# A change to a kernel

A Trainium2 kernel in Tile. Each change is traced through the code before it is run; then its result is given, and at the end why.

## The inputs

From the reference program:

~~~python
D_MODEL = 1024
BATCH = 1
SEQ = 512
DEPTH = 1
ML_HEADS = 4
ML_HEAD_DIM = 128
ML_WIDTH = ML_HEADS * ML_HEAD_DIM
ML_CHUNK = 128
CONV_WIDTH = 4
ATT_Q_HEADS = 8
ATT_KV_HEADS = 2
ATT_HEAD_DIM = 64
ATT_WIDTH = ATT_Q_HEADS * ATT_HEAD_DIM
ATT_KV_WIDTH = ATT_KV_HEADS * ATT_HEAD_DIM
WINDOW = 128
ROPE_THETA = 10000.0
D_MIX = ML_WIDTH + ATT_WIDTH
COL_SIZES = (2 * ML_WIDTH, ML_WIDTH, ML_WIDTH, ML_HEADS, ML_HEADS, ATT_WIDTH, ATT_KV_WIDTH, ATT_KV_WIDTH)
SPLIT_POINTS = tuple(sum(COL_SIZES[:i + 1]) for i in range(len(COL_SIZES) - 1))
D_IN_PROJ = sum(COL_SIZES)
N_GROUPS = 4
EXPERTS_PER_GROUP = 8
N_EXPERTS = N_GROUPS * EXPERTS_PER_GROUP
TOP_K_INNER = 2
D_EXPERT = 256
LN_EPS = 1e-5
ALPHA = (2.0 * DEPTH) ** 0.25
BETA = (8.0 * DEPTH) ** -0.25
kernel_name = "hymba_mlstm_swa_hiermoe_deepnorm"
~~~

The reference program's inputs, by name, type and shape:

~~~text
x: float32 [1, 512, 1024]
w_in: float32 [1, 1024, 2824]
conv_w: float32 [1, 4, 1024]
conv_b: float32 [1, 1024]
mlstm_gate_bias: float32 [1, 2, 4]
mlstm_norm_w: float32 [1, 512]
attn_sinks: float32 [1, 8]
w_out: float32 [1, 1024, 1024]
ln1_w: float32 [1, 1024]
ln1_b: float32 [1, 1024]
w_group_router: float32 [1, 1024, 4]
b_group_router: float32 [1, 4]
w_expert_router: float32 [1, 1024, 32]
b_expert_router: float32 [1, 32]
w_exp_gate: float32 [1, 32, 1024, 256]
w_exp_up: float32 [1, 32, 1024, 256]
w_exp_down: float32 [1, 32, 256, 1024]
ln2_w: float32 [1, 1024]
ln2_b: float32 [1, 1024]
~~~

## The kernel

This version passes the check below. Parts that the changes do not touch are left out, as marked.

~~~python
from itertools import chain
import numpy as np
import concourse.bass as bass
import concourse.tile as tile
from concourse import mybir
from concourse._compat import with_exitstack
from concourse.masks import make_identity
F32 = mybir.dt.float32
F32R = mybir.dt.float32r
BF16 = mybir.dt.bfloat16
F16 = mybir.dt.float16
I32 = mybir.dt.int32
U32 = mybir.dt.uint32
AF = mybir.ActivationFunctionType
OP = mybir.AluOpType
AX = mybir.AxisListType
ENG = mybir.EngineType
T = 512
DM = 1024
NCH = 4
P = 128
DIN = 2824
NE = 32
DE = 256
CAP = 64
NBLK = 48
ALPHA = 2.0 ** 0.25
EPS = 1e-5
BIG = 200000.0
SLOT = 1056
N0, NM, NF, NR = 10, 15, 4, 10
FRONT = {"xc", "rows", "kT", "zt", "conv", "og", "st", "x1"}
XPAIRS = 1
NV = 2
def ap_of(src, offset, dims):
    return bass.AP(tensor=src.tensor, offset=src.offset + offset, ap=dims)
@with_exitstack
def layer_kernel(ctx, tc, x, w_in, conv_w, conv_b, gate_bias, norm_w, sinks, w_out, ln1_w, ln1_b,
# ... lines 39 to 41 left out
    V, A, G, TE, SP = nc.vector, nc.scalar, nc.gpsimd, nc.tensor, nc.sync
    C = ctx.enter_context(tc.tile_pool(name="consts", bufs=1))
    W = ctx.enter_context(tc.tile_pool(name="small", bufs=2))
    PS = ctx.enter_context(tc.tile_pool(name="psum", bufs=1, space=bass.MemoryType.PSUM))
    DR = ctx.enter_context(tc.tile_pool(name="dram", bufs=1, space=bass.MemoryType.DRAM))
    ctx.enter_context(tc.manual_schedule(engines={ENG.SP}))
    pools = {}
    def open_pool(key, n, size, side):
        cm = tc.tile_pool(name=key, bufs=n, side=side, reuse_waits="tile")
        pools[key] = (cm, cm.__enter__(), size)
    def close_pool(key):
        pools.pop(key)[0].__exit__(None, None, None)
    def slot(name, dt=F32, pool=None):
        _, p_, n = pools[pool or ("front" if name in FRONT else "mix")]
        return p_.tile([P, n], dt, tag="s", name=name)
    free = []
    def open_ring(key, n, side):
        open_pool(key, n, DM, side)
        free.extend([key] * n)
    def rslot(name, dt=F32):
        key = free.pop(0)
        return slot(name, dt, key)[:, :DM], key
# ... lines 64 to 68 left out
    def bank(name, n=512, tag="m"):
        return PS.tile([P, n], F32, tag=tag, name=name, bufs={"m": 4, "t": 2, "pj": 2}[tag])
    def show(name, ap):
        if dbg is not None and name in dbg:
            SP.dma_start(dbg[name], ap)
# ... lines 74 to 76 left out
    yd = DR.tile([2 * T, DM], F32, name="yd")
    COLS = [(2048, 264), (2312, 256), (2568, 256)] + [(256 * i, 256) for i in range(8)]
    raws = {}
    def load_w(i):
        c0, n = COLS[i]
        r = []
        for h in range(2):
            t = slot("wraw", pool="wr")[:, :4 * n].rearrange("p (j n) -> p j n", j=4)
            SP.dma_start(t, ap_of(win, h * 512 * DIN + c0, [[DIN, P], [P * DIN, 4], [1, n]]))
            r.append(t)
        raws[i] = r
# ... lines 88 to 94 left out
    ident = C.tile([P, P], F32, name="ident")
    make_identity(nc, ident)
    def bload(t, src, n):
        G.dma_start(t, ap_of(src, 0, [[0, P], [1, n]]))
        return t
    gbias = bload(C.tile([P, 8], F32, name="gbias"), gate_bias, 8)
    def par(*steps):
        steps = list(steps)
        while steps:
            for g in list(steps):
                if next(g, True):
                    steps.remove(g)
    def split(hi, lo, src, eng=V):
        A.activation(hi, src, AF.Copy)
        eng.tensor_tensor(lo, src, hi, op=OP.subtract)
    def mm3(o, lh, ll, rh, rl, start, stop):
        TE.matmul(o, lh, rh, start=start, stop=False)
        TE.matmul(o, ll, rh, start=False, stop=False)
        TE.matmul(o, lh, rl, start=False, stop=stop)
    def rsqrt(o, v, n):
        G.tensor_scalar(o, v, EPS, None, op0=OP.add)
        G.tensor_tensor(o, o, mhalf[:, 0:n], op=OP.pow)
    def ln_apply(xin, st, w, b, xo):
        mv = W.tile([P, 2], F32, name="lnmv")
        V.bn_aggr(mv, st)
        rs = W.tile([P, 1], F32, name="lnrs")
        rsqrt(rs, mv[:, 1:2], 1)
        for h in range(2):
            hs = slice(h * 512, (h + 1) * 512)
            V.scalar_tensor_tensor(xin[:, hs], xin[:, hs], mv[:, 0:1], w[:, hs], op0=OP.subtract,
                                   op1=OP.mult)
            V.scalar_tensor_tensor(xo[:, hs], xin[:, hs], rs, b[:, hs], op0=OP.mult, op1=OP.add)
    xh = [slot("xh", F32R, "xt").rearrange("p (j n) -> p j n", j=2) for _ in range(4)]
    xl = [slot("xl", F32R, "xt").rearrange("p (j n) -> p j n", j=2) for _ in range(4)]
    def x_t(c):
        for g in range(2):
            p_ = bank("xt", tag="t").rearrange("p (j n) -> p j n", j=4)
            for j in range(4):
                k = g * 4 + j
                TE.transpose(p_[:, j], xc[c][:, k * P:(k + 1) * P], ident)
            for h in range(2):
                q = g * 2 + h
                split(xh[q][:, :, c * P:(c + 1) * P], xl[q][:, :, c * P:(c + 1) * P],
                      p_[:, 2 * h:2 * h + 2])
    ws = {}
    def split_w(i):
        raw = raws.pop(i)
        n = COLS[i][1]
        r = []
        for h in range(2):
            hi = slot("wh", F32R, "wr")[:, :4 * n].rearrange("p (j n) -> p j n", j=4)
            lo = slot("wl", F32R, "wr")[:, :4 * n].rearrange("p (j n) -> p j n", j=4)
            split(hi, lo, raw[h])
            r.append((hi, lo))
        ws[i] = r
    def xs_mm(o, i, c):
        for j in range(8):
            hi, lo = ws[i][j // 4]
            cs = slice(c * P, (c + 1) * P)
            mm3(o, xh[j // 2][:, j % 2, cs], xl[j // 2][:, j % 2, cs], hi[:, j % 4], lo[:, j % 4],
                j == 0, j == 7)
# ... lines 156 to 159 left out
    gates = C.tile([P, NCH, 8], F32, name="gates")
    def unit_att(i, c):
        n = COLS[i][1]
        off = [0, 264, 520][i]
        p_ = bank("pj", tag="pj")
        xs_mm(p_[:, :n], i, c)
        if i == 0:
# ... lines 167 to 169 left out
        elif i == 1:
            A.copy(tq[c][:, off:off + n], p_[:, :n])
        else:
            A.copy(tq[c][:, off:648], p_[:, :648 - off])
            A.copy(av[:, c], p_[:, 648 - off:n])
    qk = []
    def qk_of(m):
        return qk[m // 2][:, m % 2]
    def unit_qk(m):
        i, half = 3 + m // 2, m % 2
        if not half:
            qk.append(slot("qk")[:, :DM].rearrange("p (j n) -> p j n", j=2))
        p_ = bank("pj", tag="pj")
        for j in range(8):
            hi, lo = ws[i][j // 4]
# ... lines 185 to 188 left out
        acc, th = cv[:, 0:T], cv[:, T:2 * T]
        A.activation(acc, p_, AF.Identity, bias=cb[:, m:m + 1], scale=cw[:, 3, m:m + 1])
        for j in range(3):
            s = 3 - j
            V.scalar_tensor_tensor(acc[:, s:], p_[:, :T - s], cw[:, j, m:m + 1], acc[:, s:],
                                   op0=OP.mult, op1=OP.add)
        A.activation(th, acc, AF.Tanh, scale=0.5)
        V.scalar_tensor_tensor(qk_of(m), th, 1.0, acc, op0=OP.add, op1=OP.mult)
    va, og = [], []
    def unit_v(i, h):
        hf = i - 7
        if not hf:
            va.append(slot("va")[:, :2 * 516].rearrange("p (c h d) -> p c h d", c=2, h=4))
            V.memset(va[h][:, :, :, 128:129], 1.0)
        p_ = bank("pj", tag="pj").rearrange("p (c n) -> p c n", c=2)
        for a in range(2):
            xs_mm(p_[:, a], i, 2 * h + a)
        A.copy(va[h][:, :, 2 * hf:2 * hf + 2, 0:128], p_.rearrange("p c (h d) -> p c h d", h=2))
    def unit_o(i, h):
        hf = i - 9
        if not hf:
            og.append(slot("og")[:, :DM].rearrange("p (c n) -> p c n", c=2))
        hs = slice(hf * 256, (hf + 1) * 256)
        p_ = bank("pj", tag="pj").rearrange("p (c n) -> p c n", c=2)
        for a in range(2):
            xs_mm(p_[:, a], i, 2 * h + a)
        A.activation(og[h][:, :, hs], p_, AF.Tanh, scale=0.5)
        V.scalar_tensor_tensor(og[h][:, :, hs], og[h][:, :, hs], 1.0,
                               nw[:, None, hs].to_broadcast([P, 2, 256]), op0=OP.add, op1=OP.mult)
    kT = slot("kT")[:, :DM].rearrange("p (v n) -> p v n", v=2)
    attT = []
# ... lines 220 to 242 left out
    def att_t(c):
        s = rq[c]
        if c % 2 == 0:
            attT.append(slot("attT")[:, :DM].rearrange("p (c g n) -> p c g n", c=2, g=4))
        p_ = bank("qt", tag="t").rearrange("p (j n) -> p j n", j=4)
        for j in range(4):
            TE.transpose(p_[:, j], s[:, j * P:(j + 1) * P], ident)
        A.copy(attT[c // 2][:, c % 2], p_)
        p2 = bank("kt", tag="t").rearrange("p (j n) -> p j n", j=4)
        for v in range(2):
            TE.transpose(p2[:, v], s[:, 512 + v * P:512 + (v + 1) * P], ident)
        A.copy(kT[:, :, c * P:(c + 1) * P], p2[:, 0:2])
    def att_s(c, v):
        if v == 0:
            pr[c] = slot("pr")[:, :DM].rearrange("p (h n) -> p h n", h=8)
            den[c] = W.tile([P, 5, 8], F32, name="den")
# ... lines 259 to 261 left out
        for a in range(2):
            for b in range(2):
                h = 4 * v + 2 * a + b
                rows = slice(64 * b, 64 * b + 64)
                o = pe[b][:, a] if c else pe[b][:, a, 1]
                TE.matmul(o, attT[c // 2][rows, c % 2, h // 2], kT[rows, v, k0:(c + 1) * P], start=True, stop=True)
        smv = sm.rearrange("p (a b) n -> p b a n", b=2)
        for b in range(2):
            if c:
                A.copy(smv[:, b], pe[b][:, :, 0])
            else:
                G.memset(smv[:, b], -1e30)
        for b in range(2):
            V.copy_predicated(smv[:, b], ktri[:, None].to_broadcast([P, 2, P]), pe[b][:, :, 1])
        d = den[c]
        hs = slice(4 * v, 4 * v + 4)
# ... lines 278 to 281 left out
        for h in range(4 * v, 4 * v + 4):
            A.activation(pr[c][:, h], pr[c][:, h], AF.Exp, bias=d[:, 2, h:h + 1], scale=0.125,
                         accum_out=d[:, 4, h:h + 1])
        A.activation(d[:, 3, hs], d[:, 3, hs], AF.Exp)
        V.tensor_add(d[:, 4, hs], d[:, 4, hs], d[:, 3, hs])
        V.reciprocal(d[:, 4, hs], d[:, 4, hs])
        for h in range(4 * v, 4 * v + 4):
            A.activation(pr[c][:, h], pr[c][:, h], AF.Copy, scale=d[:, 4, h:h + 1])
    pT = {}
    def att_p(c, v):
        p_ = bank("pt", tag="t").rearrange("p (h n) -> p h n", h=4)
        for h in range(4):
            TE.transpose(p_[:, h], pr[c][:, 4 * v + h], ident)
        t = slot("pT")[:, :DM].rearrange("p (t h n) -> p t h n", t=2, h=4)
        pT[c, v] = t
        V.tensor_mul(t[:, 1], p_, triu[:, None].to_broadcast([P, 4, P]))
        if c:
            V.tensor_mul(t[:, 0], p_, kprev[:, None].to_broadcast([P, 4, P]))
    def att_o(c):
        p_ = bank("av")
        for t in ((0, 1) if c else (1,)):
            for v in range(2):
                TE.matmul(p_[64 * v:64 * v + 64], av[:, c - 1 + t, 64 * v:64 * v + 64],
                          pT[c, v][:, t].rearrange("p h n -> p (h n)"),
                          start=(t == 0 or c == 0), stop=(t == 1))
        A.copy(attT[c // 2][:, c % 2], p_.rearrange("p (g n) -> p g n", g=4))
# ... lines 308 to 313 left out
    mcol = C.tile([P, 4], F32, name="mcol")
    tok = C.tile([P, 4, NCH, 4], F32, name="tok")
    dec = C.tile([P, NCH, 4], F32, name="dec")
    V.memset(mcol, 0.0)
    def gates_lf():
        f = gates[:, :, 4:8]
        u = W.tile([P, NCH, 4], F32, name="glf")
        V.scalar_tensor_tensor(u, f, -1.0, f, op0=OP.mult, op1=OP.min)
        A.activation(u, u, AF.Exp)
        A.activation(u, u, AF.Ln, bias=1.0)
        V.scalar_tensor_tensor(lfp[:, :, 0:4], f, 0.0, u, op0=OP.min, op1=OP.subtract)
        V.tensor_copy(ip[:, :, 0:4], gates[:, :, 0:4])
    def gates_rows():
        l2 = lfp.rearrange("p c h -> p (c h)")
        p_ = bank("gr", tag="t")
        TE.matmul(p_[:, 0:P], l2, triu, start=True, stop=True)
        TE.matmul(p_[:, P:2 * P], ip.rearrange("p c h -> p (c h)"), ident, start=True, stop=False)
        TE.matmul(p_[:, P:2 * P], l2, ntriu, start=False, stop=True)
        ab, ta = row[0], row[1]
        V.tensor_copy(ab, p_[:, 0:P])
# ... lines 334 to 336 left out
        for c in range(NCH - 1):
            r = slice(32 * c, 32 * c + 4)
            V.scalar_tensor_tensor(mcol[32 * c + 32:32 * c + 36, 0:1], cm[r, P - 1:P], mcol[r, 0:1],
                                   ab[r, P - 1:P], op0=OP.max, op1=OP.add)
        V.tensor_scalar(cm, cm, mcol[:, 0:1], None, op0=OP.max)
        V.tensor_scalar(mcol[:, 1:2], cm[:, P - 1:P], -1.0, None, op0=OP.mult)
        V.tensor_tensor(ab, ab, cm, op=OP.add)
        A.activation(row[3], cm, AF.Exp, bias=mcol[:, 0:1], scale=-1.0)
        A.activation(row[4], ab, AF.Exp, scale=-1.0)
        A.activation(row[5], ta, AF.Exp, bias=mcol[:, 1:2])
        A.activation(mcol[:, 2:3], mcol[:, 0:1], AF.Exp, bias=mcol[:, 1:2])
        V.tensor_scalar(cm, cm, -1.0, None, op0=OP.mult)
    def gates_tok():
        p_ = bank("gt", tag="t").rearrange("p (q n) -> p q n", q=4)
        for q, r in enumerate((1, 3, 4, 5)):
            TE.transpose(p_[:, q], row[r], ident)
        V.tensor_copy(tok, p_.rearrange("p q (c h) -> p q c h", c=NCH)[:, :, :, 0:4])
        V.tensor_scalar(tok[:, 3], tok[:, 3], 0.25 * 128.0 ** -0.5, None, op0=OP.mult)
        p2 = bank("gd", tag="t")
        TE.matmul(p2[:, 0:P], mcol[:, 2:3].to_broadcast([P, P]), ident, start=True, stop=True)
        V.tensor_copy(dec, p2[:, 0:P].rearrange("p (c h) -> p c h", c=NCH)[:, :, 0:4])
    st = {}
    hml = {}
    def ml_w(c):
        p_ = bank("mw").rearrange("p (h n) -> p h n", h=4)
        TE.matmul(p_, identb, negm[:, None].to_broadcast([P, 4, P]), start=True, stop=False)
        for h in range(4):
            r = 32 * c + h
            TE.matmul(p_[:, h], ident[:, r:r + 1].to_broadcast([P, P]), row[2], start=False, stop=h == 3)
        st[c] = slot("st")[:, :DM].rearrange("p (t h n) -> p t h n", t=2, h=4)
        for h in range(4):
            A.activation(st[c][:, 0, h], p_[:, h], AF.Exp, bias=tok[:, 0, c, h:h + 1])
    def ml_s(c):
        p_ = bank("ms").rearrange("p (h n) -> p h n", h=4)
        cs = slice(c * P, (c + 1) * P)
        for h in range(4):
            TE.matmul(p_[:, h], qk_of(4 + h)[:, cs], qk_of(h)[:, cs], start=True, stop=True)
        V.scalar_tensor_tensor(st[c][:, 0], p_, 0.25 * 128.0 ** -0.5, st[c][:, 0], op0=OP.mult,
                               op1=OP.mult)
        if c < NCH - 1:
            p2 = bank("mk", tag="t").rearrange("p (h n) -> p h n", h=4)
            for h in range(4):
                TE.transpose(p2[:, h], qk_of(4 + h)[:, cs], ident)
            for h in range(4):
                A.activation(st[c][:, 1, h], p2[:, h], AF.Copy, scale=tok[:, 3, c, h:h + 1])
    def ml_n(c):
        cs = slice(c * P, (c + 1) * P)
# ... lines 384 to 388 left out
        sm = W.tile([P, 4, 4], F32, name="mls")
        for g in range(2):
            pi = bank("ni")[:, 0:258].rearrange("p (h d) -> p h d", h=2)
            for a in range(2):
                h = 2 * g + a
                TE.matmul(pi[:, a], st[c][:, 0, h], vc[:, h], start=True, stop=True)
            if c:
                pc = bank("nc")[:, 0:258].rearrange("p (h d) -> p h d", h=2)
                for a in range(2):
                    h = 2 * g + a
                    TE.matmul(pc[:, a], qk_of(h)[:, cs], cst[:, h], start=True, stop=True)
                for a in range(2):
                    h = 2 * g + a
                    A.activation(num[:, h], pc[:, a], AF.Copy, scale=tok[:, 1, c, h:h + 1])
                V.tensor_add(num[:, 2 * g:2 * g + 2], num[:, 2 * g:2 * g + 2], pi)
            else:
                A.copy(num[:, 2 * g:2 * g + 2], pi)
        V.scalar_tensor_tensor(sm[:, 0], num[:, :, 128], -1.0, num[:, :, 128], op0=OP.mult, op1=OP.max)
# ... lines 407 to 409 left out
        bs = W.tile([P, 4, 6], F32, name="mlb")
        mv = W.tile([P, 4, 2], F32, name="mlmv")
# ... lines 412 to 418 left out
    def ml_g(c):
        hc = hml[c // 2][:, c % 2].rearrange("p h d -> p (h d)")
        V.tensor_mul(hc, hc, og[c // 2][:, c % 2])
    def ml_c(c):
        vc = va[c // 2][:, c % 2]
        for g in range(2):
            pu = bank("nu")[:, 0:258].rearrange("p (h d) -> p h d", h=2)
            for a in range(2):
                h = 2 * g + a
                TE.matmul(pu[:, a], st[c][:, 1, h], vc[:, h], start=True, stop=True)
            for a in range(2):
                h = 2 * g + a
                if c:
                    V.scalar_tensor_tensor(cst[:, h], cst[:, h], dec[:, c, h:h + 1], pu[:, a],
                                           op0=OP.mult, op1=OP.add)
                else:
                    V.tensor_copy(cst[:, h], pu[:, a])
    def part(e, i):
        src = (w_gate, w_up, w_down)[i // 2][0]
        a = src[e] if isinstance(e, int) else src[bass.ds(e, 1)].rearrange("o k n -> (o k) n")
        a = a.rearrange("(p j) n -> p j n", p=P)
        return a[:, i - 4] if i >= 4 else a[:, 4 * (i % 2):4 * (i % 2) + 4]
    def load_part(e, i):
        t, key = rslot("we")
        keys.append(key)
        if i < 4:
            t = t.rearrange("p (j n) -> p j n", j=4)
        SP.dma_start(t, part(e, i))
        return t
    keys = []
    def release(p, down):
        free.extend(keys[12 * p + 8:12 * p + 12] if down else keys[12 * p:12 * p + 8])
    loads = [(p, i, b) for p in range(16) for i in range(6) for b in range(2)]
    pairs = {p: ([], []) for p in range(16)}
    def prefetch(n):
        while loads and n > 0:
            p, i, b = loads.pop(0)
            pairs[p][b].append(load_part(2 * p + b, i))
            n -= 1
    def load_pair(es):
        r = ([], [])
        for i in range(6):
            for b in range(2):
                r[b].append(load_part(es[b], i))
        return r
    def need(i):
        if i not in raws:
            load_w(i)
        split_w(i)
    with tc.manual_schedule(engines={ENG.PE, ENG.DVE, ENG.Activation}):
        x_t(0)
        need(0)
# ... lines 471 to 475 left out
    identb = C.tile([P, P], BF16, name="identb")
    G.tensor_copy(identb, ident)
    onesb = C.tile([P, P], BF16, name="onesb")
    G.memset(onesb, 1.0)
    def tri(name, mult, op, dt=F32, val=1.0, fill=0.0):
        t = C.tile([P, P], F32, name=name) if dt == F32 else W.tile([P, P], F32, name="trif", bufs=1)
        G.memset(t, val)
        G.affine_select(t, t, pattern=[[mult, P]], compare_op=op, fill=fill, base=0,
                        channel_multiplier=-mult)
        if dt == F32:
            return t
        u = C.tile([P, P], dt, name=name)
        G.tensor_copy(u, t)
        return u
    sink = bload(C.tile([P, 8], F32, name="sink"), sinks, 8)
# ... lines 491 to 495 left out
    cw = C.tile([P, 4, 8], F32, name="cw")
    for j in range(4):
        G.dma_start(cw[:, j], ap_of(conv_w, j * DM, [[1, P], [P, 8]]))
    cb = C.tile([P, 8], F32, name="cb")
# ... lines 500 to 504 left out
    ntriu = C.tile([P, P], F32, name="ntriu")
    G.tensor_scalar(ntriu, triu, -1.0, None, op0=OP.mult)
    kprev = C.tile([P, P], F32, name="kprev")
    G.tensor_scalar(kprev, triu, -1.0, 1.0, op0=OP.mult, op1=OP.add)
    nw = bload(csn[:, 512:1024], norm_w, 512)
    G.tensor_scalar(nw, nw, 0.5, None, op0=OP.mult)
    rw = C.tile([P, 8, 36], F32, name="rw")
    G.dma_start(rw[:, :, 0:4], ap_of(w_gr, 0, [[4, P], [4 * P, 8], [1, 4]]))
    G.dma_start(rw[:, :, 4:36], ap_of(w_er, 0, [[32, P], [32 * P, 8], [1, 32]]))
    rb = C.tile([P, 36], F32, name="rb")
    G.dma_start(rb[:, 0:4], ap_of(b_gr, 0, [[0, P], [1, 4]]))
    G.dma_start(rb[:, 4:36], ap_of(b_er, 0, [[0, P], [1, 32]]))
    mhalf = C.tile([P, 4], F32, name="mhalf")
    G.memset(mhalf, -0.5)
    iot = C.tile([P, 2 * P], F32, name="iot")
    G.iota(iot, pattern=[[1, 2 * P]], base=0, channel_multiplier=0, allow_small_or_imprecise_dtypes=True)
    iot64 = C.tile([P, 7], F32, name="iot64")
    G.iota(iot64, pattern=[[64, 7]], base=64, channel_multiplier=0, allow_small_or_imprecise_dtypes=True)
    destc = C.tile([P, NCH, 2], F32, name="destc")
    G.iota(destc, pattern=[[P, NCH], [T, 2]], base=1, channel_multiplier=1,
           allow_small_or_imprecise_dtypes=True)
    zt = slot("zt")[:, :DM]
    G.memset(zt, 0.0)
# ... lines 528 to 554 left out
    for u, (i, f, a) in enumerate(units):
        if 3 <= u < 11:
            SP.dma_start(yd[(u - 3) * P:(u - 2) * P], zt)
        if i not in ws:
            need(i)
        f(*a)
        for t in fill.pop(u, []):
            t[0](*t[1:])
    assert not fill
    prefetch(N0)
    wo = w_out[0]
    wos = {}
    def load_wo(kt):
        t = slot("wo", pool="wr")[:, :DM]
        if kt < 4:
            SP.dma_start(t, wo[kt * P:(kt + 1) * P])
        else:
            for v in range(2):
                SP.dma_start(t[64 * v:64 * v + 64], ap_of(wo, (512 + v * 256 + (kt - 4) * 64) * DM,
                                                          [[DM, 64], [1, DM]]))
        pool = "wr" if kt >= 4 else "xt"
        hi = slot("woh", F32R, pool)[:, :DM]
        lo = slot("wol", F32R, pool)[:, :DM]
        split(hi, lo, t, V if kt >= 4 else G)
        wos[kt] = (hi, lo)
    x1, x1h, x1l, amh, mlm, pys = [], [], [], {}, {}, {}
    def pair_of(d, c, name):
        if c // 2 not in d:
            d[c // 2] = [slot(name, F32R)[:, :DM].rearrange("p (c k n) -> p c k n", c=2, k=4)
                         for _ in range(2)]
        return [t[:, c % 2] for t in d[c // 2]]
    def att_split(c):
        hi, lo = pair_of(amh, c, "ams")
        split(hi, lo, attT[c // 2][:, c % 2])
    def ml_split(c):
        p_ = bank("mt", tag="t").rearrange("p (h n) -> p h n", h=4)
        for h in range(4):
            TE.transpose(p_[:, h], hml[c // 2][:, c % 2, h], ident)
        hi, lo = pair_of(mlm, c, "mls")
        split(hi, lo, p_)
    def out_mm(c, att, halves=(0, 1)):
        hi, lo = pair_of(amh if att else mlm, c, "")
        if att:
            pys[c] = [bank("py", tag="pj" if c == 2 else "m") for _ in range(2)]
        for h in halves:
            hs = slice(h * 512, (h + 1) * 512)
            for k in range(4):
                wh, wl = wos[4 * att + k]
                mm3(pys[c][h], hi[:, k], lo[:, k], wh[:, hs], wl[:, hs], bool(att) and k == 0,
                    not att and k == 3)
    def vec(name, src, t=None):
        t = slot(name)[:, :DM] if t is None else t
        SP.dma_start(t, ap_of(src, 0, [[0, P], [1, DM]]))
        return t
    ohs = C.tile([P, NCH, NE], BF16, name="ohs")
    rsc = slot("rsc")
    oh = rsc[:, 768:1024].rearrange("p (c k e) -> p c k e", c=NCH, k=2)
    rank = C.tile([P, NCH, 2], F32, name="rank")
    idf = C.tile([P, NCH, 2], F32, name="idf")
    cola = C.tile([P, NCH, 2], F32, name="cola")
    cwt = C.tile([P, NCH, 2], F32, name="cwt")
    gl8s = [C.tile([P, 8], F32, name=f"gl8{i}") for i in range(NCH)]
# ... lines 617 to 619 left out
    def norm_a(c, halves=(0, 1)):
        xc_ = x1[c]
        if c not in n1:
            n1[c] = (W.tile([P, 2, 6], F32, name="lnst"), W.tile([P, 4], F32, name="lnmv"))
        s6, mv = n1[c]
        for h in halves:
            hs = slice(h * 512, (h + 1) * 512)
            V.scalar_tensor_tensor(xc_[:, hs], xc_[:, hs], ALPHA, pys[c][h], op0=OP.mult, op1=OP.add)
            V.bn_stats(s6[:, h], xc_[:, hs])
        if 1 in halves:
            V.bn_aggr(mv[:, 0:2], s6)
            rsqrt(mv[:, 2:3], mv[:, 1:2], 1)
    def norm_b(c):
# ... lines 633 to 636 left out
        for h in range(2):
            hs = slice(h * 512, (h + 1) * 512)
            if c < NV:
                A.activation(xc_[:, hs], xc_[:, hs], AF.Identity, bias=mv[:, 3:4], scale=mv[:, 2:3])
                G.tensor_mul(xc_[:, hs], xc_[:, hs], l1w[:, hs])
                G.tensor_add(xc_[:, hs], xc_[:, hs], l1b[:, hs])
            else:
                V.scalar_tensor_tensor(xc_[:, hs], xc_[:, hs], mv[:, 0:1], l1w[:, hs], op0=OP.subtract,
                                       op1=OP.mult)
                yield
                V.scalar_tensor_tensor(xc_[:, hs], xc_[:, hs], mv[:, 2:3], l1b[:, hs], op0=OP.mult,
                                       op1=OP.add)
                yield
        show(f"x1{c}", xc_)
    def x1_split(c):
        v = x1[c].rearrange("p (q j) -> p j q", j=8)
        x1h.append(slot("x1h", F32R)[:, :DM].rearrange("p (j q) -> p j q", j=8))
        x1l.append(slot("x1l", F32R)[:, :DM].rearrange("p (j q) -> p j q", j=8))
        split(x1h[c], x1l[c], v, G)
    xts = {}
    def route_t(c):
        xt = slot("x1T")[:, :DM].rearrange("p (j n) -> p j n", j=8)
        xts[c] = xt
        for g in range(2):
            p_ = bank("rt", tag="t").rearrange("p (j n) -> p j n", j=4)
            for j in range(4):
                k = 4 * g + j
                TE.transpose(p_[:, j], x1[c][:, k * P:(k + 1) * P], ident)
            A.copy(xt[:, 4 * g:4 * g + 4], p_)
    pls = {}
    def route_m(c):
        pls[c] = bank("lg")
        for j in range(8):
            TE.matmul(pls[c][:, 0:36], xts[c][:, j], rw[:, j], start=j == 0, stop=j == 7)
    rds = {}
    def route_d(c):
        lg = W.tile([P, 36], F32, name="lg", bufs=4)
# ... lines 674 to 678 left out
        gm = W.tile([P, 8], F32, name="gm", bufs=4)
        gi = W.tile([P, 8], U32, name="gi")
# ... lines 681 to 684 left out
        r = W.tile([P, 12], F32, name="rr", bufs=4)
        V.tensor_copy(r[:, 3:4], gi[:, 0:1])
        yield
        og_ = W.tile([P, 4], F32, name="ohg")
# ... lines 689 to 693 left out
        ev = W.tile([P, 8], F32, name="ev", bufs=4)
        ix = W.tile([P, 8], U32, name="ix")
# ... lines 696 to 707 left out
    def route_w(c):
# ... lines 709 to 711 left out
        ex = W.tile([P, 4], F32, name="rex")
# ... lines 713 to 717 left out
        yield
        V.tensor_scalar(r[:, 9:10], r[:, 8:9], 1.0, None, op0=OP.add)
        yield
        V.reciprocal(r[:, 9:10], r[:, 9:10])
# ... lines 722 to 728 left out
    def route_r(c):
        pk = bank("rk")
        TE.matmul(pk[:, 0:NE], stril, ohs[:, c], start=True, stop=c == 0)
        for b in range(c):
            TE.matmul(pk[:, 0:NE], onesb, ohs[:, b], start=False, stop=b == c - 1)
        t2 = W.tile([P, 2, NE], F32, name="rkt")
        V.tensor_mul(t2, oh[:, c], pk[:, None, 0:NE].to_broadcast([P, 2, NE]))
        yield
        V.tensor_reduce(rank[:, c], t2, axis=AX.X, op=OP.add)
        yield
        V.scalar_tensor_tensor(cola[:, c], idf[:, c], float(CAP), rank[:, c], op0=OP.mult, op1=OP.add)
        yield
        u = W.tile([P, 2], F32, name="over")
# ... lines 742 to 745 left out
    def hot_tiles():
        return slot("ohr", F32R)[:, :DM].rearrange("p (c s) -> p c s", c=NCH)
    def hot(o, c, col):
        V.tensor_scalar(o[:, c], iot, col[:, 0:1], None, op0=OP.is_equal)
        yield
        V.scalar_tensor_tensor(o[:, c], iot, col[:, 1:2], o[:, c].bitcast(F32), op0=OP.is_equal, op1=OP.add)
        yield
    def pick(p_, j2, o, c, g, n=2):
        for s, w in enumerate((x1h, x1l)):
            TE.matmul(p_[:, j2, 0:P * n], w[c][:, 2 * g + j2], o[:, c, 0:P * n], start=c == 0 and s == 0 and j2 == 0,
                      stop=c == NCH - 1 and s == 1 and j2 == 1)
    def pick_out(xs, p_, g, n=2):
        d = xs[g // 2][:, 2 * (g % 2):2 * (g % 2) + 2, 0:P * n]
        if g % 2:
            V.tensor_copy(d, p_[:, :, 0:P * n])
        else:
            A.copy(d, p_[:, :, 0:P * n])
    def xs_tiles():
        return [slot("xs")[:, :DM].rearrange("p (j n) -> p j n", j=4) for _ in range(2)]
    def hots(p):
        o, steps = hots_of(p)
        par(steps)
        return o
    def hots_of(p):
        ts = hot_tiles()
        def steps():
            t = W.tile([P, 8], F32, name="pcol")
            V.tensor_scalar(t, cola.rearrange("p c k -> p (c k)") if p < 16 else q[:, 6], -float(P * p),
                            None, op0=OP.add)
            yield
            for c in range(NCH):
                yield from hot(ts, c, t[:, 2 * c:2 * c + 2])
        return ts, steps()
    def pairs_x(o, n):
        xs = xs_tiles()
        for g in range(4):
            p_ = bank("xp", tag="t").rearrange("p (j n) -> p j n", j=2)
            for j in range(2):
                for c in range(NCH):
                    pick(p_, j, o, c, g, n)
            pick_out(xs, p_, g, n)
        return xs
    oh0 = None
    def first_hot(c):
        nonlocal oh0
        if c == 0:
            oh0 = hot_tiles()
        return hot(oh0, c, cola[:, c])
    xp0 = []
    def first_pick(c):
        if c == 0:
            xp0.extend(bank("xp", tag=t).rearrange("p (j n) -> p j n", j=2) for t in ("pj", "pj", "m", "m"))
        for g in range(4):
            for j in range(2):
                pick(xp0[g], j, oh0, c, g)
    NP = 16 + XPAIRS
    def pair_gu(xs, b, wa, wb):
        pg = bank("pg")
        for u in range(2):
            for j in range(8):
                for ab, w in enumerate((wa, wb)):
                    TE.matmul(pg[64 * ab:64 * ab + 64, 256 * u:256 * u + 256],
                              xs[j // 4][:, j % 4, P * b + 64 * ab:P * b + 64 * ab + 64], w[2 * u + j // 4][:, j % 4],
                              start=j == 0, stop=j == 7)
        return pg
    def pair_h(pg):
        h = W.tile([P, DE], F32, name="hid")
        A.activation(h, pg[:, 0:256], AF.Silu)
        V.tensor_mul(h, h, pg[:, 256:512])
        return h
    def dn_t(h):
        ph = bank("ph", tag="t")[:, 0:256].rearrange("p (j n) -> p j n", j=2)
        hv = h.rearrange("p (q j) -> p j q", j=2)
        for j in range(2):
            TE.transpose(ph[:, j], hv[:, j], ident)
        ht = W.tile([P, DE], F32, name="ht").rearrange("p (j n) -> p j n", j=2)
        V.tensor_copy(ht, ph)
        return ht
    def dn_mm(ht, wt):
        py = [bank("yo"), bank("yo")]
        for j in range(2):
            for ab in range(2):
                w = wt(ab, 4 + j)
                for u in range(2):
                    TE.matmul(py[u][64 * ab:64 * ab + 64], ht[:, j, 64 * ab:64 * ab + 64],
                              w[:, 512 * u:512 * u + 512], start=j == 0, stop=j == 1)
        return py
    def put(ys, si):
        G.indirect_dma_start(out=yd[:, :], out_offset=bass.IndirectOffsetOnAxis(ap=si, axis=0),
                             in_=ys, in_offset=None, bounds_check=2 * T - 1, oob_is_err=False)
    def scaled(py, cs, ys=None):
        ys = slot("ys")[:, :DM] if ys is None else ys
        A.activation(ys[:, 0:512], py[0], AF.Copy, scale=cs)
        V.tensor_scalar(ys[:, 512:1024], py[1], cs, None, op0=OP.mult)
        return ys
    def finish(py, si, cs, ys=None):
        put(scaled(py, cs, ys), si)
    def held(*w):
        return lambda ab, i: w[ab][i]
    q = C.tile([P, 7, 8], F32, name="slq")
    rk8 = rank.rearrange("p c k -> p (c k)")
    id8 = idf.rearrange("p c k -> p (c k)")
    idxs = C.tile([P, NBLK // 2], I32, name="idxs")
    eid = C.tile([1, 16], I32, name="eid")
    more = C.tile([1, 2], I32, name="more")
    xcn = C.tile([NE, 10], F32, name="xcn")
    xi = C.tile([P, NE], F32, name="xi")
    xb = C.tile([P, NE], F32, name="xb")
    tv = C.tile([P, 2, NBLK // 2], F32, name="tv")
    cws = C.tile([P, NBLK // 2], F32, name="cws")
    tabs = []
    def slots_a():
        pn = bank("cnt")
        for c in range(NCH):
            TE.matmul(pn[0:NE, 0:1], ohs[:, c], onesb[:, 0:1], start=c == 0, stop=c == NCH - 1)
        V.tensor_copy(xcn[:, 8:9], pn[0:NE, 0:1])
        yield
        V.tensor_scalar(xcn[:, 0:7], iot64[0:NE], xcn[:, 8:9], None, op0=OP.is_lt)
        yield
        V.tensor_reduce(xcn[:, 9:10], xcn[:, 0:7], axis=AX.X, op=OP.add)
        yield
    def slots_b():
# ... lines 868 to 872 left out
        xcb = xcn[:, 9:10].to_broadcast([NE, P])
        TE.matmul(px[:, 0:NE], xcb, triu[0:NE, 0:NE], start=True, stop=True)
        V.tensor_copy(xi, px[:, 0:NE])
        yield
        TE.matmul(px[:, 64:64 + NE], xcb, ident[0:NE, 0:NE], start=True, stop=True)
        V.tensor_sub(xb, xi, px[:, 64:64 + NE])
        yield
# ... lines 880 to 882 left out
        yield
        V.tensor_reduce(q[:, 0], tmp, axis=AX.X, op=OP.add)
        yield
        V.tensor_tensor(tmp[:, :, 0:7], rk8[:, :, None].to_broadcast([P, 8, 7]),
                        iot64[:, None].to_broadcast([P, 8, 7]), op=OP.is_ge)
        yield
        V.tensor_reduce(q[:, 1], tmp[:, :, 0:7], axis=AX.X, op=OP.add)
        yield
        V.scalar_tensor_tensor(q[:, 2], q[:, 1], -64.0, rk8, op0=OP.mult, op1=OP.add)
        yield
        V.scalar_tensor_tensor(q[:, 3], q[:, 1], 31.0, q[:, 0], op0=OP.add, op1=OP.add)
        yield
        V.tensor_sub(q[:, 3], q[:, 3], id8)
# ... lines 896 to 901 left out
        yield
        V.scalar_tensor_tensor(q[:, 6], q[:, 3], float(CAP), q[:, 2], op0=OP.mult, op1=OP.add)
        yield
        V.tensor_tensor(ohr, iot[:, None, 0:CAP].to_broadcast([P, 8, CAP]),
# ... lines 906 to 913 left out
    def slots_c():
# ... lines 915 to 923 left out
        V.tensor_scalar(tv[:, 1], tv[:, 0], 0.0, BIG, op0=OP.is_equal, op1=OP.mult)
        V.scalar_tensor_tensor(tv[:, 1], tv[:, 0], -1.0, tv[:, 1], op0=OP.add, op1=OP.add)
        V.tensor_copy(idxs, tv[:, 1])
        ecm = rsc[0:1, 256:768].rearrange("p (a e) -> p a e", a=16)
        V.tensor_tensor(ecm, xi[0:1, None].to_broadcast([1, 16, NE]),
                        iot[0:1, 0:16, None].to_broadcast([1, 16, NE]), op=OP.is_le)
        ef = C.tile([1, 20], F32, name="ef")
        V.tensor_reduce(ef[:, 0:16], ecm, axis=AX.X, op=OP.add)
        V.tensor_scalar(eid, ef[:, 0:16], float(NE - 1), None, op0=OP.min)
        V.tensor_scalar(ef[:, 16:17], xi[0:1, NE - 1:NE], 0.5, 0.25, op0=OP.mult, op1=OP.add)
        V.tensor_copy(more[:, 0:1], ef[:, 16:17])
        V.tensor_scalar(more[:, 1:2], xi[0:1, NE - 1:NE], 2.0 * XPAIRS + 0.5, None, op0=OP.is_gt)
# ... lines 936 to 942 left out
    for c in range(NCH):
        x1.append(slot("x1")[:, :DM])
        G.tensor_copy(x1[c][:, 0:1], attT[1][:, 1, 0, 0:1])
        SP.dma_start(x1[c], x2[c * P:(c + 1) * P])
    l1w, l1b = vec("l1w", ln1_w), vec("l1b", ln1_b)
    for h in range(2):
        show(f"att{h}", attT[h].rearrange("p c g n -> p (c g n)"))
# ... lines 950 to 965 left out
    prefetch(NR)
    xs = xs_tiles()
    with tc.manual_schedule(engines={ENG.PE, ENG.DVE, ENG.Pool}):
        route_t(0)
        out_mm(2, 0)
# ... lines 971 to 998 left out
        for g in range(4):
            pick_out(xs, xp0[g], g)
        par(slots_a())
        pg = pair_gu(xs, 0, *pairs[0])
        hn, steps = hots_of(2)
        par(slots_b(), *[route_w(c) for c in range(NCH)], steps)
        hs01 = [pair_h(pg)]
        hs01.append(pair_h(pair_gu(xs, 1, *pairs[1])))
        slots_c()
    close_pool("front")
    close_pool("xt")
    open_ring("ring2", 8 + NF, "right")
    prefetch(8 + NF)
    for n, t in (("idxs", idxs), ("eid", eid), ("cwt", cwt), ("idf", idf), ("rank", rank)):
        show(n, t)
    tokc = C.tile([P, 4], F32, name="tokc")
    for k in range(2):
        t, d = tokc[:, 2 * k:2 * k + 1], tv[:, 0, 15 + k:16 + k]
        V.tensor_scalar(t, d, T + 0.5, -float(T), op0=OP.is_gt, op1=OP.mult)
        V.scalar_tensor_tensor(t, d, -1.0, t, op0=OP.add, op1=OP.add)
        V.tensor_scalar(tokc[:, 2 * k + 1:2 * k + 2], t, -2.0 * P, None, op0=OP.add)
    ys01 = [scaled(dn_mm(dn_t(hs01[p]), held(*pairs[p])), cws[:, p:p + 1]) for p in range(2)]
    xs = pairs_x(hn, 2)
    for d in range(2):
        for p in range(2):
            release(p, d > 0)
    prefetch(24)
    hn = hots(4)
    for p in range(2):
        put(ys01[p], idxs[:, p:p + 1])
    prev = None
    for p in range(2, 16):
        release(p, False)
        if p > 2:
            release(p - 1, True)
        if p + 2 < 16:
            while loads and free:
                prefetch(1)
        elif p == 14:
            pairs[16] = load_pair([SP.value_load(eid[0:1, k:k + 1], min_val=0, max_val=NE - 1)
                                   for k in range(2)])
        wa, wb = pairs.pop(p)
        h = pair_h(pair_gu(xs, p % 2, wa, wb))
        if prev:
            ht = dn_t(prev[0])
        if p % 2:
            xs = pairs_x(hn, min(2, NP - p - 1))
            if p + 3 < NP:
                hn = hots(p + 3)
        if prev:
            finish(dn_mm(ht, held(*prev[1:])), idxs[:, p - 1:p], cws[:, p - 1:p])
        prev = (h, wa, wb)
    release(15, False)
    release(15, True)
    def base(c):
        z = rslot("xa")[0]
        G.tensor_add(z.rearrange("p (q j) -> p j q", j=8), x1h[c].bitcast(F32), x1l[c].bitcast(F32))
        return z
    def tail_loads():
        ya = []
        for c in range(NCH):
            ya.append([rslot("ya")[0] for _ in range(2)])
            for k in range(2):
                SP.dma_start(ya[c][k], yd[k * T + c * P:k * T + (c + 1) * P])
        return ya
    def halves(f):
        for h in range(2):
            f(h, slice(h * 512, (h + 1) * 512))
    def add_y(z, y):
        halves(lambda h, hs: V.scalar_tensor_tensor(z[:, hs], z[:, hs], ALPHA, y[0][:, hs], op0=OP.mult, op1=OP.add))
        halves(lambda h, hs: V.tensor_add(z[:, hs], z[:, hs], y[1][:, hs]))
    zb = {}
    def comb_z(c, z):
        zb[c] = [bank("zc", tag=("pj", "m", "m", "t")[c]) for _ in range(2)]
        halves(lambda h, hs: TE.matmul(zb[c][h], ident, z[:, hs], start=True, stop=False))
    def comb_y(c, k):
        oh2, yh, yl = held_y[k]
        for t in (yh, yl):
            halves(lambda h, hs: TE.matmul(zb[c][h], oh2[:, c * P:(c + 1) * P], t[:, hs], start=False,
                                           stop=k == 1 and t is yl))
    def norm_out(c, z):
        p_ = zb[c]
        s6 = W.tile([P, 2, 6], F32, name="lnst")
        halves(lambda h, hs: V.bn_stats(s6[:, h], p_[h]))
        mv = W.tile([P, 4], F32, name="lnmv")
        V.bn_aggr(mv[:, 0:2], s6)
        rsqrt(mv[:, 2:3], mv[:, 1:2], 1)
        V.tensor_scalar(mv[:, 3:4], mv[:, 2:3], mv[:, 0:1], -1.0, op0=OP.mult, op1=OP.mult)
        for h in range(2):
            hs = slice(h * 512, (h + 1) * 512)
            A.activation(z[:, hs], p_[h], AF.Identity, bias=mv[:, 3:4], scale=mv[:, 2:3])
            V.tensor_mul(z[:, hs], z[:, hs], l2[0][:, hs])
            G.tensor_add(z[:, hs], z[:, hs], l2[1][:, hs])
        SP.dma_start(o2[c * P:(c + 1) * P], z)
    def keep(k, py):
        oh2 = rslot("oh2", F32R)[0][:, 0:T]
        for i in range(2):
            V.tensor_scalar(oh2[:, 256 * i:256 * i + 256], iot, tokc[:, 2 * k + i:2 * k + i + 1], None,
                            op0=OP.is_equal)
        yh, yl = rslot("yh", F32R)[0], rslot("yl", F32R)[0]
        cs = cws[:, 15 + k:16 + k]
        def part_(u, us):
            A.activation(yh[:, us], py[u], AF.Copy, scale=cs)
            V.scalar_tensor_tensor(yl[:, us], py[u], cs, yh[:, us], op0=OP.mult, op1=OP.subtract)
        halves(part_)
        held_y.append((oh2, yh, yl))
    held_y = []
    l2 = [vec("l2", w, rslot("l2")[0]) for w in (ln2_w, ln2_b)]
    xa = [base(c) for c in range(NCH)]
    ya = tail_loads()
    keep(0, dn_mm(dn_t(prev[0]), held(*prev[1:])))
    wa, wb = pairs.pop(16)
    pg = pair_gu(xs, 0, wa, wb)
    for c in range(2):
        add_y(xa[c], ya[c])
    comb_z(0, xa[0])
    comb_y(0, 0)
    keep(1, dn_mm(dn_t(pair_h(pg)), held(wa, wb)))
    comb_y(0, 1)
    for c in range(NCH):
        if c:
            if c > 1:
                add_y(xa[c], ya[c])
            comb_z(c, xa[c])
            comb_y(c, 0)
            comb_y(c, 1)
        norm_out(c, xa[c])
    dcol = C.tile([P, 8], F32, name="dcol")
    def dyn_pair(it):
        ig = W.tile([P, 1], I32, name="dig")
        V.tensor_copy(ig, idxs[:, bass.ds(it + 16, 1)])
        cs = W.tile([P, 1], F32, name="dcs")
        V.tensor_copy(cs, cws[:, bass.ds(it + 16, 1)])
        V.tensor_scalar(dcol, dcol, -float(P), None, op0=OP.add)
        es = [SP.value_load(eid[0:1, bass.ds(it * 2 + i, 1)], min_val=0, max_val=NE - 1)
              for i in range(2)]
        o = hot_tiles()
        for c in range(NCH):
            par(hot(o, c, dcol[:, 2 * c:2 * c + 2]))
        xd = pairs_x(o, 1)
        wd = [rslot("wd")[0] for _ in range(2)]
        def dload(ab, i):
            w = wd[ab]
            SP.dma_start(w.rearrange("p (j n) -> p j n", j=4) if i < 4 else w, part(es[ab], i))
            return w
        pg = bank("pg")
        for u in range(2):
            for g in range(2):
                for ab in range(2):
                    w = dload(ab, 2 * u + g).rearrange("p (j n) -> p j n", j=4)
                    for j in range(4):
                        TE.matmul(pg[64 * ab:64 * ab + 64, 256 * u:256 * u + 256],
                                  xd[g][:, j, 64 * ab:64 * ab + 64], w[:, j], start=g + j == 0,
                                  stop=g + j == 4)
        finish(dn_mm(dn_t(pair_h(pg)), dload), ig, cs, xd[0].rearrange("p j n -> p (j n)"))
    free.extend(["ring0"] * N0 + ["ring1"] * NR + ["ring2"] * (8 + NF))
    nmore = nc.values_load(more[0:1, 1:2], min_val=0, max_val=1)
    with tc.For_i(0, nmore, 1):
        V.tensor_scalar(dcol, q[:, 6], -float(P * (NP - 1)), None, op0=OP.add)
        nx = nc.values_load(more[0:1, 0:1], min_val=0, max_val=8)
        with tc.For_i(XPAIRS, nx, 1) as it:
            dyn_pair(it)
        xa = [base(c) for c in range(NCH)]
        ya = tail_loads()
        for c in range(NCH):
            add_y(xa[c], ya[c])
            comb_z(c, xa[c])
            comb_y(c, 0)
            comb_y(c, 1)
            norm_out(c, xa[c])
    close_pool("ring2")
    close_pool("ring1")
    close_pool("mix")
    close_pool("ring0")
_INS = ["x", "w_in", "conv_w", "conv_b", "mlstm_gate_bias", "mlstm_norm_w", "attn_sinks", "w_out",
        "ln1_w", "ln1_b", "w_group_router", "b_group_router", "w_expert_router", "b_expert_router",
        "w_exp_gate", "w_exp_up", "w_exp_down", "ln2_w", "ln2_b"]
def rope_tables():
    half = 32
    inv = (np.float32(10000.0) ** (-np.arange(half, dtype=np.float32) / np.float32(half))).astype(np.float32)
    ang = np.arange(T, dtype=np.float32)[:, None] * inv[None, :]
    c, s = np.cos(ang).astype(np.float32), np.sin(ang).astype(np.float32)
    return (np.ascontiguousarray(np.concatenate([c, c], 1)),
            np.ascontiguousarray(np.concatenate([-s, s], 1)))
def kernel(**inputs):
    import concourse.bacc as bacc
    from concourse.bass_utils import run_bass_kernel_spmd
    nc = bacc.Bacc("TRN2", target_bir_lowering=False, num_devices=1)
    arrays, args = {}, []
    named = [(n, np.ascontiguousarray(inputs[n])) for n in _INS]
    named += list(zip(("rope_cos", "rope_sin"), rope_tables()))
    for name, a in named:
        arrays[f"in_{name}"] = a
        args.append(nc.dram_tensor(f"in_{name}", a.shape, mybir.dt.from_np(a.dtype),
                                   kind="ExternalInput").ap())
    args.append(nc.dram_tensor("out_0", (1, T, DM), F32, kind="ExternalOutput").ap())
    with tile.TileContext(nc) as tc:
        layer_kernel(tc, *args)
    r = run_bass_kernel_spmd(nc, [arrays], core_ids=[0])
    return r.results[0]["out_0"]
~~~

## The check

Each version is built for the chip and then run in the instruction-level simulator with its race detector on. The run must end, and the outputs must be finite and agree with the reference within bounds. A version can fail by a data race, a semaphore race, a deadlock, NaN or inf, wrong values, a read of memory that it has not written, or a refusal by the build. The simulator fills memory that was never written with NaN and refuses most reads of bytes that still belong to an earlier tile. Tile gives a tile its slot at its first write; tiles of one tag take their slots in the order in which the code first writes them, while other ready work may be reordered; a deadlock over slots is found when the kernel is built. The race detector takes semaphore waits and drains, with what follows from them, as order. Queue order serves between TensorE's matmuls and transposes, except in the row-tile case below; on another engine it does not order a compute instruction's write after an earlier compute instruction's read, whatever the distance. It also counts as data races, when nothing orders them, two engines on one PSUM bank and 32-partition quadrant, reads included; two matmuls from different row tiles of one tiling mode into one bank and quadrant; and two Pool instructions in which different Q7 cores both read or both write the same 16 partitions, the cores being counted from each operand's start partition. A wait on an engine's compute instruction covers its earlier compute instructions. Most reads of SBUF or PSUM bytes last written under another tensor's name are refused, padding included.

## Change 1, to the kernel above

~~~diff
--- before.py
+++ after.py
@@ -1048,11 +1048,10 @@
         if prev:
             finish(dn_mm(ht, held(*prev[1:])), idxs[:, p - 1:p], cws[:, p - 1:p])
         prev = (h, wa, wb)
-    release(15, False)
-    release(15, True)
     def base(c):
         z = rslot("xa")[0]
         G.tensor_add(z.rearrange("p (q j) -> p j q", j=8), x1h[c].bitcast(F32), x1l[c].bitcast(F32))
+        A.activation(z, z, AF.Copy, scale=ALPHA)
         return z
     def tail_loads():
         ya = []
@@ -1064,13 +1063,16 @@
     def halves(f):
         for h in range(2):
             f(h, slice(h * 512, (h + 1) * 512))
-    def add_y(z, y):
-        halves(lambda h, hs: V.scalar_tensor_tensor(z[:, hs], z[:, hs], ALPHA, y[0][:, hs], op0=OP.mult, op1=OP.add))
-        halves(lambda h, hs: V.tensor_add(z[:, hs], z[:, hs], y[1][:, hs]))
+    def add_y(eng, z, y):
+        halves(lambda h, hs: eng.tensor_add(z[:, hs], z[:, hs], y[:, hs]))
     zb = {}
     def comb_z(c, z):
-        zb[c] = [bank("zc", tag=("pj", "m", "m", "t")[c]) for _ in range(2)]
-        halves(lambda h, hs: TE.matmul(zb[c][h], ident, z[:, hs], start=True, stop=False))
+        if c not in zb:
+            zb[c] = [bank("zc", tag=("pj", "m", "m", "t")[c]) for _ in range(2)]
+            first = True
+        else:
+            first = False
+        halves(lambda h, hs: TE.matmul(zb[c][h], ident, z[:, hs], start=first, stop=False))
     def comb_y(c, k):
         oh2, yh, yl = held_y[k]
         for t in (yh, yl):
@@ -1090,39 +1092,56 @@
             V.tensor_mul(z[:, hs], z[:, hs], l2[0][:, hs])
             G.tensor_add(z[:, hs], z[:, hs], l2[1][:, hs])
         SP.dma_start(o2[c * P:(c + 1) * P], z)
+    def keep_slots():
+        held_y.append((rslot("oh2", F32R)[0][:, 0:T], rslot("yh", F32R)[0], rslot("yl", F32R)[0]))
     def keep(k, py):
-        oh2 = rslot("oh2", F32R)[0][:, 0:T]
+        oh2, yh, yl = held_y[k]
         for i in range(2):
             V.tensor_scalar(oh2[:, 256 * i:256 * i + 256], iot, tokc[:, 2 * k + i:2 * k + i + 1], None,
                             op0=OP.is_equal)
-        yh, yl = rslot("yh", F32R)[0], rslot("yl", F32R)[0]
         cs = cws[:, 15 + k:16 + k]
         def part_(u, us):
             A.activation(yh[:, us], py[u], AF.Copy, scale=cs)
             V.scalar_tensor_tensor(yl[:, us], py[u], cs, yh[:, us], op0=OP.mult, op1=OP.subtract)
         halves(part_)
-        held_y.append((oh2, yh, yl))
     held_y = []
-    l2 = [vec("l2", w, rslot("l2")[0]) for w in (ln2_w, ln2_b)]
+    keep_slots()
+    l2 = [vec("l2w", ln2_w), vec("l2b", ln2_b, rslot("l2b")[0])]
     xa = [base(c) for c in range(NCH)]
     ya = tail_loads()
     keep(0, dn_mm(dn_t(prev[0]), held(*prev[1:])))
+    release(15, True)
+    keep_slots()
     wa, wb = pairs.pop(16)
-    pg = pair_gu(xs, 0, wa, wb)
-    for c in range(2):
-        add_y(xa[c], ya[c])
-    comb_z(0, xa[0])
-    comb_y(0, 0)
-    keep(1, dn_mm(dn_t(pair_h(pg)), held(wa, wb)))
-    comb_y(0, 1)
-    for c in range(NCH):
-        if c:
-            if c > 1:
-                add_y(xa[c], ya[c])
-            comb_z(c, xa[c])
-            comb_y(c, 0)
-            comb_y(c, 1)
-        norm_out(c, xa[c])
+    with tc.manual_schedule(engines={ENG.PE, ENG.DVE, ENG.Pool}):
+        h = pair_h(pair_gu(xs, 0, wa, wb))
+        ht = dn_t(h)
+        comb_z(0, xa[0])
+        comb_y(0, 0)
+        comb_z(3, xa[3])
+        comb_y(3, 0)
+        keep(1, dn_mm(ht, held(wa, wb)))
+        add_y(G, xa[1], ya[1][0])
+        comb_z(0, ya[0][0])
+        comb_z(0, ya[0][1])
+        comb_y(0, 1)
+        add_y(V, xa[1], ya[1][1])
+        comb_z(1, xa[1])
+        comb_y(1, 0)
+        comb_y(1, 1)
+        norm_out(0, xa[0])
+        add_y(V, xa[2], ya[2][0])
+        add_y(V, xa[2], ya[2][1])
+        comb_z(2, xa[2])
+        comb_y(2, 0)
+        comb_y(2, 1)
+        norm_out(1, xa[1])
+        comb_z(3, ya[3][0])
+        comb_z(3, ya[3][1])
+        comb_y(3, 1)
+        norm_out(2, xa[2])
+        norm_out(3, xa[3])
+    zb.clear()
     dcol = C.tile([P, 8], F32, name="dcol")
     def dyn_pair(it):
         ig = W.tile([P, 1], I32, name="dig")
@@ -1161,8 +1180,8 @@
         xa = [base(c) for c in range(NCH)]
         ya = tail_loads()
         for c in range(NCH):
-            add_y(xa[c], ya[c])
-            comb_z(c, xa[c])
+            for t in (xa[c], *ya[c]):
+                comb_z(c, t)
             comb_y(c, 0)
             comb_y(c, 1)
             norm_out(c, xa[c])
~~~

### Trace

1. The diff, by hunk.
- Hunk 1 drops `release(15, False)` and `release(15, True)` (the `free` list) and adds an in-place ScalarE scale by ALPHA to `xa` in `base`.
- Hunk 2 makes `add_y` a plain add on a given engine; `comb_z` takes its banks (pj, m, m, t) and sets `start` only on the first call per chunk.
- Hunk 3 splits `keep_slots` from `keep`, moves `l2w` to pool "mix", moves `release(15, True)`, reorders the tail under a manual PE/DVE/Pool order, and clears `zb`.
- Hunk 4 feeds `xa`, `ya[c][0]` and `ya[c][1]` through `comb_z` inside the dynamic loop.

2. Does `free.pop(0)` run dry? The openings of ring0 and ring1 are left out; the last `free.extend` gives sizes 10, 10, 12, so 32 keys. Pops before the tail: 17 pairs × 12 = 204. Pushes: 24 for pairs 0 and 1, 14 × 8 = 112 for p = 2..15, 13 × 4 = 52 for down parts 2..14, total 188. Left: 32 + 188 − 204 = 16. The removed `release(15, False)` repeated the one at p = 15. The new tail pops 3 + 1 + 4 + 8 = 16, then `release(15, True)` adds 4 and the second `keep_slots` pops 3. One key remains. The removed lines were list bookkeeping and carried no waits.

3. Which rings? The list is FIFO. In blocks of four keys, a = ring0, b = ring1, c = ring2, d = two ring0 and two ring1; B0..B15 = a a d b b c c c a a b b d c c c. From p = 3, B[3p+7] = B[3p], B[3p+8] = B[3p+1], B[3p+9] = B[3p−1].
- B16..B30 = a b a d c b c a c a d b b c c.
- B31..B45 = c a a b b d c c c a b a d c b.
- B46..B54 = c a c a d b b c c.
Pair 15's down weights are B47 (a), pair 16 is B48..B50 (c, a, d), and `free` is B51..B54 (b b c c). Totals: ring0 10, ring1 10, ring2 12, as the constants require. So `held_y[0]`, `l2b` and four `xa` take 8 ring1 slots, the eight `ya` take ring2, and `held_y[1]` takes ring0.

4. Can these tiles wait on each other for slots? The 8 ring1 slots come from B41 and B45, the ring2 ones from B44 and B46, all last read inside the p loop. The first writes in ring1 run `l2b`, `xa`, then `oh2`, `yh`, `yl`; each finds a slot freed by earlier work, in any order. `held_y[1]` is first written in `keep(1, ...)`, after B47's last reader `dn_mm(dn_t(prev[0]), ...)`. No cycle forms.

5. Does "mix" hold `l2w`? NM = 15. On the printed lines the live tiles are `x1h` 4, `x1l` 4, `xs` 2, at most the last `ohr` and `ys` tiles, and `l2w`: about 13. In `dyn_pair`: 8 + `l2w` + `o` + 2 `xd` = 12. `vec` writes `t[:, :DM]` by DMA, and `norm_out` reads the same columns as `l2[0][:, hs]`.

6. Ring slots in the dynamic loop. `free` is now 11 ring0 keys, then ring1. `wd` takes 2 of ring0, `xa` 4, `ya[0]`, `ya[1]` and `ya[2][0]` 5; the last three `ya` go to ring1, which has 10 − 4 = 6 slots. Ring0 has 10 − 3 = 7, as `held_y[1]` stays live. Is 9 tiles in 7 slots a deadlock? `wd` is dead after the inner loop. Four `xa` and three `ya` fill 7. `ya[1][1]` needs `ya[0][0]`, whose last reader is `comb_z(0, t)`; that needs only `xa[0]`, that load and the pj banks. `ya[2][0]` needs `ya[0][1]`, read next. Neither depends on an `o2` store behind it on SP, so the loads proceed.

7. PSUM banks under the fixed PE order (m 4, t 2, pj 2). `pg` takes one m bank beside the two `yo` of `keep(0)`. `ph` takes one t bank and is freed by `V.tensor_copy(ht, ph)`, which precedes everything later on DVE; `zb[3]` then takes both t banks, and no t tile follows until `norm_out(3)`. `zb[0]` takes both pj banks. `dn_mm(ht, ...)` takes two m banks, `zb[1]` the other two (`pg` freed by `pair_h`), and `zb[2]` the `yo` banks freed by `keep(1)`. All eight banks go to `zb` in turn, and nothing else asks for one before the norms.

8. Accumulation. The Trainium skill, "PSUM — Partial Sum Buffer", states that a first matmul clears the written-bits over its bank on the quadrants it writes, and warns against two groups open in one bank and quadrant that both start. Each `zb[c][h]` is a whole bank with one group. Chunk 0: `xa` with `start=first` true, y0, `ya[0][0]`, `ya[0][1]`, y1 with stop on `yl`. Chunk 3 has the same order. Chunks 1 and 2: two adds in SBUF, then `comb_z`, y0, y1. The interleaved `dn_mm` starts fall on other banks. All `comb` matmuls contract over 128 partitions, so no row tiles differ within a bank.

9. Values. Old sum: ALPHA·x1 + ya0 + ya1 + held terms. New: `base` scales once by `scale=ALPHA`, `add_y` no longer scales, and each chunk receives both `ya` and both held terms once. `zb.clear()` makes the loop's first `comb_z(c, xa[c])` take new banks with start true; without it that call would have start false on the old banks. The loop's `base` applies ALPHA too.

10. New operands and writers. The ScalarE Copy reads `z`, all 1024 columns of which `G.tensor_add` wrote through the q, j rearrangement; Tile's wait on that tile orders them. `add_y(G, xa[1], ya[1][0])` has SBUF operands only, all starting at partition 0, so each Q7 core keeps its 16 partitions; the two halves are disjoint. `add_y(V, xa[1], ya[1][1])` follows through the tile dependency. `ya` as a moving operand is F32 against F32 `ident`, 512 columns, written by its own DMA. `comb_y(c, 1)` always follows `keep(1)`, and `held_y[1]` exists by then.

11. Engine order. DVE: `pair_h`, `ht`, `keep(1)`, add on `xa[1]`, `norm_out(0)`, adds on `xa[2]`, norms 1, 2, 3. Pool: add on `xa[1]`, then `rsqrt` and bias adds per chunk. PE's `comb_z(1)` needs the DVE add, which needs the Pool add, first in Pool's block and waiting only on `base` and a load. `comb_z(2)` needs adds behind `norm_out(0)`, whose group closed earlier on PE. `lnst` and `lnmv` have 2 buffers and are freed chunk by chunk. Every wait points backwards.

12. Weighing. No step led to a fault. The tightest places are the exact 16-key count, closed by `release(15, True)` standing before the second `keep_slots()`, and ring0's reuse in the loop, closed by `comb_z(c, t)` freeing `ya[0]`. The riskiest new access is the repeated accumulation into `zb[c]`, closed by `start=first` with `zb.clear()`. The forecast is a pass, with a slot deadlock at build as the remaining risk.

Verdict before the run: it passes the check (chance of passing: 85 in 100).

### Result

The version passed the check.

## Why change 1 passed

A near version deadlocked:

~~~text
DeadlockException: Deadlock detected!
Tile yl_4952 (needed by I-4954, InstTensorScalarPtr from kernel.py::1106) is waiting for a slot of tag 's' of pool 'ring1' (bufs=10); all of that tag's slots are held by l2_4901, l2_4903, we_4709, we_4711, xa_4905, xa_4908, xa_4911, xa_4914, ya_4917, ya_4918.
If the tiles on a line above must be live at the same time, raise bufs= for their tag or give some of them another tag.
  line 1213, in kernel: with tile.TileContext(nc) as tc:
~~~

From that version to this one:

~~~diff
--- before.py
+++ after.py
@@ -1049,6 +1049,4 @@
             finish(dn_mm(ht, held(*prev[1:])), idxs[:, p - 1:p], cws[:, p - 1:p])
         prev = (h, wa, wb)
-    release(15, False)
-    release(15, True)
     def base(c):
         z = rslot("xa")[0]
@@ -1095,10 +1093,11 @@
             G.tensor_add(z[:, hs], z[:, hs], l2[1][:, hs])
         SP.dma_start(o2[c * P:(c + 1) * P], z)
+    def keep_slots():
+        held_y.append((rslot("oh2", F32R)[0][:, 0:T], rslot("yh", F32R)[0], rslot("yl", F32R)[0]))
     def keep(k, py):
-        oh2 = rslot("oh2", F32R)[0][:, 0:T]
+        oh2, yh, yl = held_y[k]
         for i in range(2):
             V.tensor_scalar(oh2[:, 256 * i:256 * i + 256], iot, tokc[:, 2 * k + i:2 * k + i + 1], None,
                             op0=OP.is_equal)
-        yh, yl = rslot("yh", F32R)[0], rslot("yl", F32R)[0]
         cs = cws[:, 15 + k:16 + k]
         def part_(u, us):
@@ -1106,10 +1105,12 @@
             V.scalar_tensor_tensor(yl[:, us], py[u], cs, yh[:, us], op0=OP.mult, op1=OP.subtract)
         halves(part_)
-        held_y.append((oh2, yh, yl))
     held_y = []
-    l2 = [vec("l2", w, rslot("l2")[0]) for w in (ln2_w, ln2_b)]
+    keep_slots()
+    l2 = [vec("l2w", ln2_w), vec("l2b", ln2_b, rslot("l2b")[0])]
     xa = [base(c) for c in range(NCH)]
     ya = tail_loads()
     keep(0, dn_mm(dn_t(prev[0]), held(*prev[1:])))
+    release(15, True)
+    keep_slots()
     wa, wb = pairs.pop(16)
     with tc.manual_schedule(engines={ENG.PE, ENG.DVE, ENG.Pool}):
~~~

The risk lies in the `free` list: `release` puts a ring key back for the next tile at once, but Tile grants the slot only after the old tile's last reader. The message shows the rule: a tile waits while all 10 slots of tag 's' are held.

Before the tail `free` holds 204 pops against 32 + 188 pushes, 16 keys: 8 ring1, then 8 ring2. The near version popped `l2` 2, `xa` 4 and two `ya` from ring1; with `we_4709` and `we_4711`, likely pair 16's two ring1 weights, that is the message's 10 holders. Its `ya` then took 6 ring2 keys, `oh2` and `yh` the last 2, and `yl` got a key from the repeated `release(15, False)`, a ring1 key already handed out. `yl`'s write in `keep(0)` waits on tiles freed only in the manually ordered tail or after it: there, on PE, `comb_y(0, 0)`, which reads `yl`, comes before the `dn_mm(ht, held(wa, wb))` that frees pair 16's weights and before the work that frees `ya[0]`, `xa` and `l2`, so the wait closes a cycle. The same `release` lines stand in the original kernel; there `add_y(xa[0], ya[0])` reads `ya[0]` on DVE and does not need `yl`, so it could free two ring1 slots first.

This version drops the repeated release, pops exactly 3 + 1 + 4 + 8 = 16 keys, with `l2w` moved to "mix", and calls `release(15, True)` only after `keep(0, ...)`. Every key popped in the tail then stands for a ring slot whose old tile has its last reader earlier in the code. The pass settles nothing about the chip.

The trace in hindsight. Steps 2 to 4 decided it: the 16-key count, the repeated `release(15, False)`, and each tail tile mapped to a slot freed by earlier work. The message's ring1 holders agree with step 3's sequence. Steps 2 and 3 rested on the left-out openings of ring0 and ring1, and step 5's "about 13" on printed lines only. The result settles the slot-deadlock doubt for steps 4 to 7, as such deadlocks are found at build. Whether the dynamic loop body executed is not shown, so step 9's claim about `zb.clear()` is not run.

To carry over. When a kernel hands out pool slots through its own free list and a change fixes the engine order, count the keys per ring and check that no key is released twice and that no reader which must free a slot stands, in the fixed order, behind work that needs the waiting tile.
